# A change to a kernel

A Trainium2 kernel in raw Bass. Each change is traced through the code before it is run; then its result is given, and at the end why.

## The inputs

From the reference program:

~~~python
D_MODEL = 1024
BATCH = 1
SEQ = 1024
DEPTH = 2
DEC_BATCH = 8
DEC_SEQ = 8
PAST_LEN = 1024
PAGE_SIZE = 128
HEAD_DIM = 64
A_HEADS = 16
A_KV_HEADS = 4
A_GROUP = A_HEADS // A_KV_HEADS
A_WINDOW = 128
A_Q_W = A_HEADS * HEAD_DIM
A_KV_W = A_KV_HEADS * HEAD_DIM
A_QKV_WIDTH = A_Q_W + 2 * A_KV_W
B_SLOTS = 8
B_PATTERNS = ((128, 1), (512, 4), (2048, 16))
B_N_GROUPS = len(B_PATTERNS)
B_HEADS = B_N_GROUPS * B_SLOTS
B_MAX_WINDOW = max(w for w, _ in B_PATTERNS)
D_FF = -(-8 * D_MODEL // (3 * 256)) * 256
N_A_LAYERS = DEPTH // 2
N_B_LAYERS = DEPTH - N_A_LAYERS
BLOCK = 128
EPS = 1e-6
NEG = -1e30
kernel_name = 'yoco_swa_sink_dilated_decode_step'
_drawn_inputs = setup_inputs
def setup_inputs(seed: int = 0) -> dict:
    key = jax.random.key(seed)
    ks = jax.random.split(key, 18)
    wa = min(A_WINDOW, PAST_LEN)
    wb = min(B_MAX_WINDOW, PAST_LEN)
    def nrm(k, shape, scale=1.0):
        return scale * jax.random.normal(k, shape, jnp.float32)
    return {
        'x_prompt': nrm(ks[0], (BATCH, SEQ, D_MODEL)),
        'x_sample': nrm(ks[1], (DEC_BATCH, DEC_SEQ, D_MODEL)),
        'cache_a_k': nrm(ks[2], (N_A_LAYERS, DEC_BATCH, wa, A_KV_HEADS, HEAD_DIM)),
        'cache_a_v': nrm(ks[3], (N_A_LAYERS, DEC_BATCH, wa, A_KV_HEADS, HEAD_DIM)),
        'cache_b_k': nrm(ks[4], (DEC_BATCH, wb, B_SLOTS, HEAD_DIM)),
        'cache_b_v': nrm(ks[5], (DEC_BATCH, wb, B_SLOTS, HEAD_DIM)),
        'g_attn': 1.0 + nrm(ks[6], (DEPTH, D_MODEL), 0.05),
        'g_ffn': 1.0 + nrm(ks[7], (DEPTH, D_MODEL), 0.05),
        'w_qkv_a': nrm(ks[8], (N_A_LAYERS, D_MODEL, A_QKV_WIDTH), D_MODEL ** -0.5),
        'sinks_a': nrm(ks[9], (N_A_LAYERS, A_HEADS), 0.5),
        'w_o_a': nrm(ks[10], (N_A_LAYERS, A_Q_W, D_MODEL), A_Q_W ** -0.5),
        'g_kv': 1.0 + nrm(ks[11], (D_MODEL,), 0.05),
        'w_kv_s': nrm(ks[12], (D_MODEL, 2 * B_SLOTS * HEAD_DIM), D_MODEL ** -0.5),
        'w_q_b': nrm(ks[13], (N_B_LAYERS, D_MODEL, B_HEADS * HEAD_DIM), D_MODEL ** -0.5),
        'w_o_b': nrm(ks[14], (N_B_LAYERS, B_SLOTS * HEAD_DIM, D_MODEL), (B_SLOTS * HEAD_DIM) ** -0.5),
        'w_gate_up': nrm(ks[15], (DEPTH, D_MODEL, 2 * D_FF), D_MODEL ** -0.5),
        'w_down': nrm(ks[16], (DEPTH, D_FF, D_MODEL), D_FF ** -0.5),
        'g_final': 1.0 + nrm(ks[17], (D_MODEL,), 0.05),
    }
def setup_inputs(seed=0):
    import zlib
    import numpy as np
    out = dict(_drawn_inputs(seed))
    spreads = {}
    factors = {}
    for name, (base, spread) in spreads.items():
        noise = np.random.default_rng([zlib.crc32(name.encode()), seed]).standard_normal(out[name].shape)
        drawn = base * np.exp(spread * noise) if base else spread * noise
        out[name] = __import__('jax').numpy.asarray(drawn.astype(out[name].dtype))
    for name, factor in factors.items():
        out[name] = (out[name] * factor).astype(out[name].dtype)
    return out
~~~

## The kernel

This version passes the check below. Parts that the changes do not touch are left out, as marked.

~~~python
import numpy as np
import concourse.bass as bass
from concourse import mybir
from concourse.alu_op_type import AluOpType as ALU
F32 = mybir.dt.float32
F32R = mybir.dt.float32r
ACT = mybir.ActivationFunctionType
P = 128
DM = 1024
SEQ = 1024
NEWB, NEWT = 8, 8
NEW = NEWB * NEWT
TOK = SEQ + NEW
KT = DM // P
HD = 64
A_HEADS, A_KV, A_GRP = 16, 4, 4
# ... lines 17 to 24 left out
SCALE = HD ** -0.5
UNSCALE = 1.0 / SCALE
CH = ((0, 384), (384, 384), (768, TOK - 768))
MT = -(-TOK // P)
# ... lines 29 to 44 left out
class Plan:
    def __init__(self):
        self.first, self.groups, self.count, self.depth, self.order = {}, {}, {}, {}, []
# ... lines 48 to 56 left out
    def end(self, name):
        return self.first[name] + self.count[name]
    def next(self, name):
        at = self.order.index(name) + 1
# ... lines 61 to 63 left out
PLAN = Plan()
def program(nc, t):
    from contextlib import ExitStack
    ctx = ExitStack()
    with ctx:
        base = [16512]
        def at(name, shape, off, dt=F32):
            return nc.alloc_sbuf_tensor_at(name, shape, dt, offset=off)
# ... lines 72 to 76 left out
        XT = at("XT", [P, KT * TOK], take(KT * W4))
        o_xh, o_xl = take(KT * W4 + 256), take(KT * W4 + 256)
        XH = at("XH", [P, KT * TOK + 64], o_xh, F32R)
        XL = at("XL", [P, KT * TOK + 64], o_xl, F32R)
        o_raw, o_wh, o_wl = take(8192), take(8192), take(8192)
        RAW = at("RAW", [P, 2, KT * P], o_raw)
        WH = at("WH", [P, 2, KT * P], o_wh, F32R)
        WL = at("WL", [P, 2, KT * P], o_wl, F32R)
        IDN = at("IDN", [P, P], take(512))
# ... lines 86 to 93 left out
        SM = at("SM", [P, 96], take(384))
        R = base[0]
        assert R + 80000 <= 229344, R
        HH = at("HH", [P, FCH[0] * TOK], R, F32R)
        HL = at("HL", [P, FCH[0] * TOK], R + FCH[0] * W4, F32R)
        GT = at("GT", [P, TOK], R + 52224)
        HT = at("HT", [P, TOK], R + 56576)
        SQ = at("SQ", [P, 2, TOK], R + 60928)
        RB = at("RB", [P, TOK], R + 71680)
        SQS = at("SQS", [P, MT * P], R + 76032)
        YT = at("YT", [P, KT, TOK], R)
        QA = at("QA", [P, 2, SEQ], R)
        KA = at("KA", [P, 2 * TOK], R + 8192)
        VA = at("VA", [P, MT, 256], R + 16896)
# ... lines 108 to 124 stand in the diff
        KNB = at("KNB", [P, 4, NEW], R + 68608)
        VNB = at("VNB", [P, 512], R + 69632)
        VST = at("VST", [P, MT, 512], R)
        WH2 = at("WH2", [P, 2, KT * P], R + 18432, F32R)
        WL2 = at("WL2", [P, 2, KT * P], R + 26624, F32R)
        VG = [at("VG0", [P, 8, 512], o_xh), at("VG1", [P, 8, 512], o_xh + 16384)]
        KP = [at("KP4", [P, 4 * SEQ], o_xl), at("KP16", [P, 4 * SEQ], o_xl + 16384)]
        TAB = [at("TAB1", [P, 8, 256], o_raw), at("TAB4", [P, 8, 256], R), at("TAB16", [P, 8, P], R + 8192)]
        UST = [at("UST0", [P, UROW], o_xh + 32768), at("UST1", [P, UROW], o_xl + 32768)]
        KC = at("KC", [P, 2, 4, KEPT], R + 12288)
        VC = at("VC", [P, 2, 6, 512], R + 36864)
        SQN = at("SQN", [P, NG, 4, 32], o_xl)
        TSB = at("TSB", [P, R16 + R4 + R1], o_xl + 1536)
        TSN = at("TSN", [P, NG, NEW], R + 79872)
        TSW = at("TSW", [P, NG, 120], o_xl + 6144)
        PSB = at("PSB", [P, 2, SCOLS], o_xl + 7584)
        PTS = at("PTS", [P, 7, P], o_xl + 18336)
        OM = at("OM", [P, 512], o_xl + 21920)
        OS = at("OS", [P, P], o_xl + 34400)
        PNB = at("PNB", [P, KEPT + NEW], o_xl + 23968)
        MG = [at("MG0", [P, NG, UROW], o_xl + 27296), at("MG1", [P, NG, UROW], R)]
# ... lines 146 to 152 stand in the diff
            kc0 kc1 vc0 vc1 tsb sb_tab sb_stage sb_zero sb_s sb_ttr sb_exp sb_p sb_tr sb_evA sb_evD sb_pv sb_os sb_otr sb_oh sb_ol
            turn mg0 mg1 m_min m_d m_w m_sum m_c m_add m_om m_tr m_hi m_lo rows_out copies""".split()
        S = {n: ctx.enter_context(nc.semaphore("s_" + n)) for n in names}
        xin = [ctx.enter_context(nc.semaphore(f"s_xin{k}")) for k in range(KT)]
        block = ctx.enter_context(nc.Block())
        ds = bass.ds
        def bank_parts(j):
            return ((PS[:, 3 * j:3 * j + 2, 0:384], 0, 768), (PS[:, 3 * j + 2:3 * j + 3, 0:CH[2][1]], 768, CH[2][1]))
        def like(ap, j_cols):
            return ap.rearrange("p (c n) -> p c n", c=2 if j_cols == 768 else 1)
        def loop(eng, lo, hi, body):
            if hi - lo == 1:
                body(lo)
            elif hi > lo:
                with eng.Fori(lo, hi, 1) as i:
                    body(i)
        def groups_done(eng, name):
            for j in range(2):
                eng.wait_ge(S[f"free{j}"], PLAN.groups[name] + PLAN.count[name] // 2)
# ... lines 172 to 185 left out
        def store_u(sp, body0, dst, g, lo=0, hi=4):
# ... lines 187 to 197 left out
            loop(sp, lo, hi, body)
        def store_q(n, j, r):
            q = QB[:, n * SEQ:(n + 1) * SEQ].rearrange("p (r i) -> p r i", r=r)
            for c, w in ((0, 384), (1, 384), (2, 256)):
                src = PS[:, 3 * j + c, 0:w].rearrange("p (i r) -> p r i", r=r)
# ... lines 203 to 214 stand in the diff
            if g == 1:
                return lambda u, first: P if u < 4 else 256
            return lambda u, first: P
        def v_bank(which, m):
            return (6, 7, 0, 1, 2, 3, 4, 5)[(m + MT * (which == 2)) % 8]
        def v_phase(eng, s, which, dst, is_act):
            for m in range(0 if is_act else 1, MT, 2):
                if m == MT - 1:
                    eng.wait_ge(S["slab"], s + 2)
                else:
                    eng.wait_ge(S["vps"], (MT - 1) * which + m + 1)
                if is_act:
                    nc.scalar.activation(dst(m), PS[:, v_bank(which, m), 0:256], ACT.Copy, scale=RST[:, m:m + 1]).then_inc(S["vev_act"], 1)
# ... lines 228 to 234 left out
        def _(sp):
            def slab(s, j, nk, src):
                if not (isinstance(s, int) and s < 2):
                    sp.wait_ge(S["wh"], s - 1)
                    sp.wait_ge(S["wl"], s - 1)
                sp.dma_start(RAW[:, j, 0:nk * P], src).then_inc(S[f"raw{j}"], 16)
            def slabs(name, w, skip=0, upto=None):
                s0, n, nk = PLAN.first[name], PLAN.count[name], PLAN.depth[name]
                def pair(i):
                    for j in range(2):
                        src = w[2 * i + j] if isinstance(i, int) else w[ds(2 * i + j, 1)].rearrange("a p n -> (a p) n")
                        slab(s0 + 2 * i + j, j, nk, src)
                loop(sp, skip, n // 2 if upto is None else upto, pair)
            sp.dma_start(GAIN[:], t["gains"]).then_inc(S["gain"], 16)
            slabs("kA", t["w_kA"])
            for k in range(KT):
                sp.dma_start(XT[:, k * TOK:(k + 1) * TOK], t["xT"][k]).then_inc(xin[k], 16)
            sp.dma_start(IDN[:], t["ident"]).then_inc(S["const"], 16)
            slabs("vA", t["w_vA"])
            sp.dma_start(TABA[:], t["tabA"]).then_inc(S["tabA"], 16)
            sp.dma_start(SINK[:], t["sinks"]).then_inc(S["tabA"], 16)
# ... lines 256 to 264 stand in the diff
            for k in range(KT):
                sp.wait_ge(S["ohi"], k + 1)
                sp.wait_ge(S["olo"], k + 1)
                sp.dma_start(XT[:, k * TOK:(k + 1) * TOK], t["xT"][k]).then_inc(xin[k], 16)
            slabs("oA", t["w_oA"], 1)
# ... lines 270 to 276 left out
            sp.wait_ge(S["wl"], PLAN.end("qB"))
            sp.dma_start(TAB[0][:], t["tabB1"]).then_inc(S["tab1"], 16)
            sp.wait_ge(S["slab"], PLAN.end("qB"))
            sp.wait_ge(S["vst_out"], 32)
            vrow = t["bv"]
            sp.dma_start(VG[0][:], vrow[0:SEQ].rearrange("(n p) d -> p n d", p=P)).then_inc(S["vg0"], 16)
# ... lines 283 to 313 left out
            def merge_load(b, j):
                src = t["u"][:, ds(b * P, P), :].rearrange("g p d -> p g d")
# ... lines 316 to 347 left out
        def _(pool):
# ... lines 349 to 352 left out
            def scale(name, gain, lo=0, hi=None):
# ... lines 354 to 379 left out
            groups_done(pool, "kA")
            ka = KA[:].rearrange("p (a n) -> p a n", a=2)
            pool.dma_start(t["akT"], ka[:, :, SEQ - P:TOK]).then_inc(S["rows_out"], 16)
            pool.wait_ge(S["vev_act"], 5)
            pool.wait_ge(S["vev_dve"], 4)
            pool.dma_start(t["avN"][0:P], VA[:, 7, :]).then_inc(S["rows_out"], 16)
            pool.dma_start(t["avN"][P:P + NEW], VA[0:NEW, 8, :]).then_inc(S["rows_out"], 16)
# ... lines 387 to 398 stand in the diff
            for c in range(len(FCH)):
                scale(f"gu0{c}", 1)
            scale("kB", 2)
            scale("vB", 2)
            scale("qB", 3, 0, 1)
            groups_done(pool, "kB")
# ... lines 405 to 408 left out
            pool.dma_start(t["bv"][0:SEQ].rearrange("(n p) d -> p n d", p=P), VST[:, 0:8, :]).then_inc(S["vst_out"], 16)
            pool.dma_start(t["bv"][SEQ:TOK], VST[0:NEW, 8, :]).then_inc(S["vst_out"], 16)
# ... lines 411 to 417 left out
            def reorder(p, x):
                r = PATTERNS[1 + x][1]
                nc.gpsimd.tensor_copy(KP[x][:, ds(p * SEQ, SEQ)].rearrange("p (r i) -> p r i", r=r),
                                      KB[:, ds(p * SEQ, SEQ)].rearrange("p (i r) -> p r i", r=r)).then_inc(S["kperm"], 1)
# ... lines 422 to 431 left out
            pool.wait_ge(S["slab"], PLAN.end("qB"))
# ... lines 433 to 439 left out
            def sample(b, first, merged=None):
# ... lines 441 to 444 left out
                for kk in range(2):
                    src = QNB[64 * kk:64 * kk + 64, :, ds(b * NEWT, NEWT)]
                    dst = SQN[64 * kk:64 * kk + 64, :, :, 8 * kk:8 * kk + 8].rearrange("p g a n -> p (g a) n")
                    nc.gpsimd.tensor_copy(dst, src).then_inc(S["sb_stage"], 1)
# ... lines 449 to 482 left out
        def _(act):
            def split_hi(name, x, j, to=WH, after=2):
# ... lines 485 to 491 left out
                nc.scalar.copy(to[:, j, 0:nk * P], RAW[:, j, 0:nk * P]).then_inc(S["wh"], 1)
            def t_phase(name, evac, prefetch=True):
                s0, n = PLAN.first[name], PLAN.count[name]
                def pair(i, last=False):
                    for j in range(2):
                        if not last:
                            split_hi(name, 2 * i + j + 2, j)
                        elif prefetch and PLAN.next(name):
                            split_hi(PLAN.next(name), j, j)
                        if evac:
                            evac(i, j, s0 + 2 * i + j)
                loop(act, 0, n // 2 - 1, pair)
                pair(n // 2 - 1, True)
# ... lines 505 to 507 left out
            def squares(norm, k, j):
# ... lines 509 to 511 left out
                nc.scalar.activation(SQ[:, j, :], XT[:, ds(k * TOK, TOK)], ACT.Square).then_inc(S["sq"], 1)
            def high(k):
                nc.scalar.copy(XH[:, ds(k * TOK, TOK)], XT[:, ds(k * TOK, TOK)]).then_inc(S["xh"], 1)
            def after_o(norm, name):
                act.wait_ge(S["slab"], PLAN.end(name))
                for k in range(KT - 1):
                    high(k)
                act.wait_ge(S["free1"], PLAN.groups[name] + KT // 2)
                high(KT - 1)
                squares(norm, KT - 1, 1)
            def roots(norm, columns=False):
                for c, (a, w) in enumerate(CH):
                    act.wait_ge(S["sums"], PLAN_S[norm] + c + 1)
                    nc.scalar.activation(RB[:, a:a + w], PS[:, 6 + c % 2, 0:w], ACT.Sqrt, bias=EPSB[:],
                                         scale=1.0 / DM).then_inc(S["std"], 1)
                if columns:
                    act.wait_ge(S["sums"], PLAN_S[norm] + 4)
                    nc.scalar.activation(STD[:], PS[:, 7, 0:MT], ACT.Sqrt, bias=EPSB[:], scale=1.0 / DM).then_inc(S["std"], 1)
# ... lines 530 to 532 left out
                high(k)
                squares(0, k, k % 2)
            act.wait_ge(S["eps"], 1)
            roots(0, True)
            t_phase("kA", None)
# ... lines 538 to 575 stand in the diff
                    act.wait_ge(S["ttr"], U + 1)
                    for kk in range(2):
                        h = 2 * u + kk
                        ins = nc.scalar.activation(SB[:, u % 4, kk, 0:w], SB[:, u % 4, kk, 0:w], ACT.Exp,
                                                   bias=SM[:, h:h + 1], scale=-1.0, accum_out=SM[:, 16 + h:17 + h])
                    ins.then_inc(S["exp"], 1)
                def evac(i, u, w):
# ... lines 583 to 586 left out
                    nc.scalar.copy(PT[:, 1, 0:2 * w], PS[:, 3, 0:2 * w]).then_inc(S["pev1"], 1)
# ... lines 588 to 601 left out
                loop(act, 1 + peel, n_bodies, lambda i: body(i, i - 1))
                body(n_bodies, n_bodies - 1, cur=False)
            act.wait_ge(S["tsa"], 32)
            for b in range(NEWB):
# ... lines 606 to 620 stand in the diff
                def evac(i, j, s):
                    k = 2 * i + j
                    if not split and isinstance(k, int) and k == KT - 1:
                        return
                    act.wait_ge(S[f"free{j}"], PLAN.groups[name] + i + 1)
# ... lines 626 to 629 left out
            t_phase("oA", evac_sq(1, "oA"))
            after_o(1, "oA")
            roots(1)
            act.wait_ge(S["rows_out"], 48)
            def ffn(l):
                for c, nf in enumerate(FCH):
                    h0, fill0 = PLAN_H[l][c], PLAN.groups[f"gu{l}{c}"]
                    def evac_gu(i, j, s, h0=h0, fill0=fill0):
# ... lines 638 to 640 left out
                        else:
                            act.wait_ge(S["free1"], fill0 + i + 1)
                            nc.scalar.copy(HH[:, ds(i * TOK, TOK)], HT[:]).then_inc(S["hh"], 1)
                    t_phase(f"gu{l}{c}", evac_gu)
                    if c == len(FCH) - 1:
                        t_phase(f"dn{l}{c}", evac_sq(2 + 2 * l, f"dn{l}{c}", split=l == 0))
                        if l == 1:
                            act.wait_ge(S["free1"], PLAN.groups[f"dn{l}{c}"] + KT // 2)
# ... lines 649 to 662 left out
            act.wait_ge(S["slab"], PLAN.end("qB"))
            for g in range(NG):
                attention(32 * g, 4, int(g == 0), widths_b(g), None)
            def sample(b, j):
                act.wait_ge(S["sb_ttr"], 4 * b + 4)
                nc.scalar.activation(PSB[:, j, :], PSB[:, j, :], ACT.Exp, bias=SM[:, 3:4], scale=-1.0,
                                     accum_out=SM[:, 8:9]).then_inc(S["sb_exp"], 1)
# ... lines 670 to 677 left out
            def sample_out(b):
# ... lines 679 to 683 left out
                for kk in range(2):
                    src = PS[64 * kk:64 * kk + 64, 2, 0:P].rearrange("p (a n) -> p a n", a=4)[:, :, 8 * kk:8 * kk + 8]
# ... lines 686 to 722 left out
        def _(dve):
# ... lines 724 to 727 left out
            def t_phase(name, evac, prefetch=True, peel=False):
                s0, n, nk = PLAN.first[name], PLAN.count[name], PLAN.depth[name]
                def pair(i, last=False):
                    for j in range(2):
                        s = s0 + 2 * i + j
                        if not last:
                            split_lo(s + 2, j, nk)
                        elif prefetch and PLAN.next_depth(name):
                            split_lo(s + 2, j, PLAN.next_depth(name))
                        if evac:
                            evac(i, j, s)
                if peel:
                    pair(0)
                loop(dve, int(peel), n // 2 - 1, pair)
                pair(n // 2 - 1, True)
# ... lines 743 to 793 left out
            def attention(units0, n_bodies, peel, widths, table, loaded, init, stats, stats_read, norm, extra):
                first_of_all = lambda i: i == 0 and units0 == 0
                def scores(i, u, w):
# ... lines 797 to 804 left out
                    for kk in range(2):
                        h = 2 * u + kk
                        ins = nc.vector.tensor_tensor_reduce(
                            out=SB[:, u % 4, kk, 0:w], in0=PS[:, u % 2, kk * w:(kk + 1) * w], in1=table(u, kk, w),
                            scale=-SCALE, scalar=init(h), op0=ALU.add, op1=ALU.min, accum_out=SM[:, h:h + 1])
# ... lines 810 to 838 left out
                loop(dve, 1 + peel, n_bodies, lambda i: body(i, i - 1))
                body(n_bodies, n_bodies - 1, cur=False)
            def queries_a(s):
                j = s % 2
                dve.wait_ge(S["slab"], PLAN.first["qA"] + s + 1)
                for off, w in ((0, 384), (384, 384), (768, 256)):
# ... lines 845 to 908 stand in the diff
            nc.vector.reciprocal(SM[:, 48:56], SM[:, 40:48]).then_inc(S["sa_p"], 1)
            dve.wait_ge(S["sa_p"], 2)
            nc.vector.tensor_tensor(PSA[:], PSA[:], SM[:, 48:56].unsqueeze(2).to_broadcast([P, NEWB, 192]),
# ... lines 912 to 922 stand in the diff
            def add_residual(n, j, s, reloaded=False):
                dve.wait_ge(S["slab"], s + 1)
                if reloaded:
                    for k in (n,) if isinstance(n, int) else range(2, KT):
                        dve.wait_ge(xin[k], 32)
                for ps, off, w in bank_parts(j):
                    x = like(XT[:, ds(n * TOK + off, w)], w)
# ... lines 930 to 942 left out
            def after_o(norm, name):
                dve.wait_ge(S["slab"], PLAN.end(name))
# ... lines 945 to 955 left out
            def ffn(l):
                for c, nf in enumerate(FCH):
                    h0, fill0 = PLAN_H[l][c], PLAN.groups[f"gu{l}{c}"]
                    def evac_gu(i, j, s, h0=h0, fill0=fill0):
                        dve.wait_ge(S["slab"], s + 1)
# ... lines 961 to 1025 left out
            def sample(b, j):
# ... lines 1027 to 1032 left out
                for bank, c0, w, tab, off in segs:
                    nc.vector.tensor_tensor_reduce(out=PSB[:, j, off:off + w], in0=PS[:, bank, c0:c0 + w], in1=tab,
                                                   scale=-SCALE, scalar=1e38 if n == 0 else SM[:, n - 1:n], op0=ALU.add,
# ... lines 1036 to 1068 left out
            def sums(b, j):
# ... lines 1070 to 1091 left out
            def sample_out(b):
                for kk in range(2):
                    dve.wait_ge(S["sb_oh"], 2 * b + kk + 1)
                    src = PS[64 * kk:64 * kk + 64, 2, 0:P].rearrange("p (a n) -> p a n", a=4)[:, :, 8 * kk:8 * kk + 8]
# ... lines 1096 to 1133 left out
        def _(pe):
            mm = nc.tensor.matmul
            def tiles(x, first=0):
                return lambda k, a, n: x[:, (k + first) * TOK + a:(k + first) * TOK + a + n]
            def slab(s, j, nk, hi, lo, fill, operand):
                pe.wait_ge(S["wl"], s + 1)
                if not (isinstance(fill, int) and fill == 0):
                    pe.wait_ge(S[f"free{j}"], fill)
                for k in range(nk):
                    if operand:
                        operand(k)
                    for n, (w, x) in enumerate(((WH, hi), (WH, lo), (WL, hi))):
                        for c, (a, width) in enumerate(CH):
                            ins = mm(PS[:, 3 * j + c, 0:width], w[:, j, k * P:(k + 1) * P], x(k, a, width),
                                     start=(k == 0 and n == 0), stop=(k == nk - 1 and n == 2))
                ins.then_inc(S["slab"], 1)
            def t_phase(name, hi, lo, operand, norm=None, columns=False):
                s0, n, nk, g0 = PLAN.first[name], PLAN.count[name], PLAN.depth[name], PLAN.groups[name]
                def pair(i):
                    for j in range(2):
                        slab(s0 + 2 * i + j, j, nk, hi, lo, g0 + i, operand)
                        if norm is not None and isinstance(i, int) and i + j == 0:
                            sums(norm, columns)
                if norm is not None:
                    pair(0)
                loop(pe, 0 if norm is None else 1, n // 2, pair)
            def sums(norm, columns=False):
# ... lines 1161 to 1195 left out
            XHT, XLT = tiles(XH), tiles(XL)
# ... lines 1197 to 1253 left out
            def dense_a(s, k):
                j, first = s % 2, PLAN.first["qA"]
                if k == 0:
                    pe.wait_ge(S["wl"], first + s + 1)
                for n, (w, x) in enumerate(((WH, XH), (WH, XL), (WL, XH))):
                    for c, (a, width) in enumerate(CH):
                        if k == 0 and n == 0 and s:
                            if c < 2:
                                pe.wait_ge(S["qev"], 3 * (s - 1) + c + 1)
                            else:
                                pe.wait_ge(S[f"free{1 - j}"], PLAN.groups["qA"] + (s - 1) // 2 + 1)
                        ins = mm(PS[:, c, 0:width], w[:, j, k * P:(k + 1) * P], x[:, k * TOK + a:k * TOK + a + width],
# ... lines 1266 to 1283 stand in the diff
                for kk in range(2):
                    for c in range(w // P):
# ... lines 1286 to 1349 stand in the diff
                    norm = 1 + 2 * l if c == 0 else None
                    t_phase(f"gu{l}{c}", XHT, XLT, xn_ready(norm) if c == 0 else None, norm)
                    t_phase(f"dn{l}{c}", tiles(HH), tiles(HL), lambda k: pe.wait_ge(S["hx"], h0 + k + 1))
            ffn(0)
            t_phase("kB", XHT, XLT, xn_ready(2), 2, True)
# ... lines 1355 to 1357 left out
            t_phase("qB", XHT, XLT, None)
            groups_done(pe, "qB")
            def keys_b(g):
                src = KB if g == 0 else KP[g - 1]
# ... lines 1362 to 1474 left out
def host_tables():
# ... lines 1476 to 1493 left out
    new = (w >= 0) & (w < 8) & (dn >= 0)
# ... lines 1495 to 1513 left out
def kernel(**inputs):
# ... lines 1515 to 1571 left out
    new = lambda z: z[P:].reshape(NEWB, NEWT, A_KV, HD)
# ... lines 1573 to 1576 left out
~~~

## The check

Each version is built for the chip and then run in the instruction-level simulator with its race detector on. The run must end, and the outputs must be finite and agree with the reference within bounds. A version can fail by a data race, a semaphore race, a deadlock, NaN or inf, wrong values, a read of memory that it has not written, or a refusal by the build. The simulator fills memory that was never written with NaN and refuses most reads of bytes that still belong to an earlier tile. The race detector takes semaphore waits and drains, with what follows from them, as order. Queue order serves between TensorE's matmuls and transposes, except in the row-tile case below; on another engine it does not order a compute instruction's write after an earlier compute instruction's read, whatever the distance. It also counts as data races, when nothing orders them, two engines on one PSUM bank and 32-partition quadrant, reads included; two matmuls from different row tiles of one tiling mode into one bank and quadrant; and two Pool instructions in which different Q7 cores both read or both write the same 16 partitions, the cores being counted from each operand's start partition. A wait on an engine's compute instruction covers its earlier compute instructions. Most reads of SBUF or PSUM bytes last written under another tensor's name are refused, padding included.

## Change 1, to the kernel above

~~~diff
--- before.py
+++ after.py
@@ -108,17 +108,17 @@
         TABA = at("TABA", [P, 16, 256], R + 26112)
         QNA = at("QNA", [P, 8, NEW], R + 42496)
         QNS = at("QNS", [P, 2, NEWB, 32], R + 44544)
-        SA = at("SA", [P, 4, 2, 260], R + 46592)
-        PA = at("PA", [P, 2, 512], R + 54912)
+        SA = at("SA", [P, 6, 2, 260], R + 46592)
+        PA = at("PA", [P, 2, 512], R + 59072)
         STG = at("STG", [P, 16, P], R + 71680)
         SB = at("SB", [P, 4, 2, 256], o_wh)
         PT = at("PT", [P, 2, 512], o_wl)
         KCA = at("KCA", [P, NEWB, 2, P], R + 26112)
-        VCA = at("VCA", [P, NEWB, 256], R + 59008)
+        VCA = at("VCA", [P, NEWB, 256], R + 63168)
         PSA = at("PSA", [P, NEWB, 192], R + 46592)
-        PTA = at("PTA", [P, NEWB, P], R + 54912)
+        PTA = at("PTA", [P, NEWB, P], R + 59072)
         PTN = at("PTN", [P, NEWB, P], R + 34304)
-        TSA = at("TSA", [P, P + 120], R + 67200)
+        TSA = at("TSA", [P, P + 120], R + 76032)
         QB = at("QB", [P, 12 * SEQ], R)
         KB = at("KB", [P, 4 * SEQ], R + 49152)
         QNB = at("QNB", [P, 12, NEW], R + 65536)
@@ -146,7 +146,7 @@
         PS = ctx.enter_context(nc.psum_tensor("PS", [P, 8, 512], F32))
         names = """raw0 raw1 wh wl slab free0 free1 vps vev_act vev_dve const ones gain pad
             sq sqs sums std rb eps xh xn silu gt yg yp yt yout scaled hh hx
-            qev a_score a_ttr a_exp a_rl a_norm a_tr a_pev0 a_pev1 a_pv a_out ohi olo xre
+            qev a_free a_score a_ttr a_exp a_rl a_norm a_tr a_pev0 a_pev1 a_pv a_out ohi olo xre
             stage clear score ttr exp tr pev0 pev1 pv stat onorm0 onorm1
             tabA nsink tab1 tab4 tab16 kperm vnew vst_out vg0 vg1 ust0 ust1
             cA tsa sa_q sa_s sa_ttr sa_exp sa_es sa_p sa_tr sa_evA sa_evD sa_pv sa_out sa_outlo
@@ -203,12 +203,13 @@
                 rb = RB[:, 384 * c:384 * c + w].rearrange("p (i r) -> p r i", r=r)
                 nc.vector.tensor_tensor(q[:, :, 384 * c // r:(384 * c + w) // r], src, rb, ALU.mult)
             nc.vector.tensor_tensor(QNB[:, n, :], PS[:, 3 * j + 2, 256:320], RB[:, SEQ:TOK], ALU.mult).then_inc(S[f"free{j}"], 1)
-        UNITS = 64
-        TR_LAG, PV_LAG_A = 3, 4
+        STEPS = 32
+        TR_LAG, PV_LAG_A = 2, 3
         def width_a(U):
             return P if U % 8 == 0 else 256
-        def split_at(U, at):
-            return 2 + U // 8 if U % 8 == at and U < 64 else None
+        def split_at(s, at):
+            return 2 + s // 4 if s % 4 == at and s < STEPS else None
+        OUT_AT = {25: (0, 1), 26: (2, 3), 27: (4,), 28: (5,), 31: (6,), 34: (7,)}
         def widths_b(g):
             if g == 0:
                 return lambda u, first: P if first and u < 4 else 256
@@ -256,9 +257,10 @@
             slabs("qA", t["w_qA"])
             sp.wait_ge(S["sqs"], KT)
             sp.dma_start(VCA[:], t["av_in"].rearrange("b k d -> k b d")).then_inc(S["cA"], 16)
+            sp.wait_ge(S["sums"], 4)
             sp.dma_start(TSA[:], t["tabSA"]).then_inc(S["tsa"], 16)
             sp.dma_start(SINKS[:, 0:1], t["sinkS"]).then_inc(S["tsa"], 16)
-            sp.wait_ge(S["a_ttr"], UNITS // 2)
+            sp.wait_ge(S["a_ttr"], STEPS)
             for a in range(2):
                 sp.dma_start(KCA[:, :, a, :], t["ak_in"].rearrange("b (a p) k -> a p b k", a=2)[a]).then_inc(S["cA"], 16)
             slabs("oA", t["w_oA"], 0, 1)
@@ -387,12 +389,12 @@
             for x in (2, 3):
                 scale_one("qA", x, 0)
             def weigh(U):
-                w, b = width_a(U), U % 4
+                w, b = width_a(U), U % 6
                 pool.wait_ge(S["a_rl"], U + 1)
                 p = SA[:, b, :, 256 - w:256]
-                nc.gpsimd.tensor_tensor(p, p, SM[:, 16 + 2 * b:18 + 2 * b].unsqueeze(2).to_broadcast([P, 2, w]),
+                nc.gpsimd.tensor_tensor(p, p, SM[:, 24 + 2 * b:26 + 2 * b].unsqueeze(2).to_broadcast([P, 2, w]),
                                         ALU.mult).then_inc(S["a_norm"], 1)
-            for U in range(UNITS):
+            for U in range(2 * STEPS):
                 weigh(U)
                 if U % 8 == 5 and U // 8 < 4:
                     scale_one("qA", 4 + U // 8, 0)
@@ -538,38 +540,44 @@
             act.wait_ge(S["rb"], 4)
             v_phase(act, PLAN.first["vA"], 0, lambda m: VA[:, m, :], True)
             start("qA")
-            def split_a(U):
-                x = split_at(U, 1)
+            def split_a(s):
+                x = split_at(s, 0)
                 if x is not None:
                     split_hi(*(("qA", x, x % 2) if x < 8 else ("oA", x - 8, x % 2)))
             def exp_a(U):
-                w, b = width_a(U), U % 4
+                w, b = width_a(U), U % 6
                 act.wait_ge(S["a_ttr"], U + 1)
                 for kk in range(2):
                     h = 2 * b + kk
                     ins = nc.scalar.activation(SA[:, b, kk, 256 - w:257], SA[:, b, kk, 256 - w:257], ACT.Exp,
-                                               bias=SM[:, h:h + 1], scale=-1.0, accum_out=SM[:, 8 + h:9 + h])
+                                               bias=SM[:, h:h + 1], scale=-1.0, accum_out=SM[:, 12 + h:13 + h])
                 ins.then_inc(S["a_exp"], 1)
-            def probs_a(V):
-                act.wait_ge(S["a_tr"], V + 1)
-                if V >= 2:
-                    act.wait_ge(S["a_pv"], V - 1)
-                w = width_a(V)
-                nc.scalar.copy(PA[:, 1, 0:2 * w], PS[:, 5, 0:2 * w]).then_inc(S["a_pev1"], 1)
+            def probs_a(p):
+                act.wait_ge(S["a_tr"], 2 * p + 2)
+                if p:
+                    act.wait_ge(S["a_pv"], p)
+                nc.scalar.copy(PA[:, 1, :], PS[:, 5, :]).then_inc(S["a_pev1"], 1)
             def out_a(n):
-                act.wait_ge(S["a_pv"], 4 * n + 4)
+                act.wait_ge(S["a_pv"], 2 * n + 2)
                 at = (n // 2) * TOK + 512 * (n % 2)
                 nc.scalar.copy(XT[:, at:at + 512], PS[:, 6 + n % 2, :]).then_inc(S["a_out"], 1)
-            for U in range(UNITS + PV_LAG_A):
-                V = U - TR_LAG
-                if 0 <= V < UNITS and V % 2 == 1:
-                    probs_a(V)
-                if U < UNITS:
-                    exp_a(U)
-                split_a(U)
-                V = U - PV_LAG_A
-                if V >= 0 and V % 4 == 3:
-                    out_a(V // 4)
+            def out_hi(k):
+                if k < KT - 1:
+                    act.wait_ge(S["a_free"], k + 1)
+                else:
+                    act.wait_ge(S["slab"], PLAN.end("qA"))
+                nc.scalar.copy(XH[:, k * TOK:k * TOK + SEQ], XT[:, k * TOK:k * TOK + SEQ]).then_inc(S["ohi"], 1)
+            for s in range(STEPS + PV_LAG_A):
+                if s < STEPS:
+                    exp_a(2 * s)
+                    exp_a(2 * s + 1)
+                if 0 <= s - TR_LAG < STEPS:
+                    probs_a(s - TR_LAG)
+                if s >= PV_LAG_A and (s - PV_LAG_A) % 2 == 1:
+                    out_a((s - PV_LAG_A) // 2)
+                split_a(s)
+                for k in OUT_AT.get(s, ()):
+                    out_hi(k)
             def attention(units0, n_bodies, peel, widths, finish):
                 def exp_unit(i, u, w):
                     U = units0 + 8 * i + u
@@ -606,15 +614,14 @@
                 act.wait_ge(S["sa_ttr"], 2 * b + 2)
                 nc.scalar.activation(PSA[:, b, :], PSA[:, b, :], ACT.Exp, bias=SM[:, b:b + 1], scale=-1.0,
                                      accum_out=SM[:, 16 + b:17 + b]).then_inc(S["sa_exp"], 1)
-                nc.scalar.copy(XH[:, b * TOK:b * TOK + SEQ], XT[:, b * TOK:b * TOK + SEQ]).then_inc(S["ohi"], 1)
             nc.scalar.activation(SM[:, 32:40], SM[:, 0:8], ACT.Exp, bias=SINKS[:, 0:1]).then_inc(S["sa_es"], 1)
             for q in range(2):
                 act.wait_ge(S["sa_tr"], q + 1)
-                nc.scalar.copy(PTA[:, 4 * q:4 * q + 4, :], PS[:, 2 + q, :].rearrange("p (b n) -> p b n", b=4)).then_inc(S["sa_evA"], 1)
+                nc.scalar.copy(PTA[:, 4 * q:4 * q + 4, :], PS[:, (2, 5)[q], :].rearrange("p (b n) -> p b n", b=4)).then_inc(S["sa_evA"], 1)
             for a in range(2):
                 act.wait_ge(S["sa_pv"], a + 1)
                 for kk in range(2):
-                    src = PS[64 * kk:64 * kk + 64, 6 + a, :].rearrange("p (b k g i) -> p k g b i", b=8, k=2, g=4)[:, kk]
+                    src = PS[64 * kk:64 * kk + 64, (2, 5)[a], :].rearrange("p (b k g i) -> p k g b i", b=8, k=2, g=4)[:, kk]
                     dst = XH[64 * kk:64 * kk + 64, 0:KT * TOK].rearrange("p (k n) -> p k n", k=KT)[:, 4 * a:4 * a + 4, SEQ:TOK]
                     nc.scalar.copy(dst.rearrange("p g (b i) -> p g b i", b=8), src).then_inc(S["sa_out"], 1)
             def evac_sq(norm, name, split=False):
@@ -845,64 +852,78 @@
                     times_rms(QA[:, j, off:off + w], 0, off, w).then_inc(S["qev"], 1)
                 times_rms(QNA[:, s, :], 0, SEQ, NEW).then_inc(S[f"free{j}"], 1)
             def scores_a(U):
-                w, b, u = width_a(U), U % 4, U // 8
-                dve.wait_ge(S["a_score"], U + 1)
-                if U >= 4:
-                    dve.wait_ge(S["a_tr"], U - 3)
+                w, b, u = width_a(U), U % 6, U // 8
+                dve.wait_ge(S["a_score"], U // 2 + 1)
+                if U >= 6:
+                    dve.wait_ge(S["a_tr"], U - 5)
                 nc.vector.tensor_copy(SA[:, b, :, 256:257], NSINK[:, 2 * u:2 * u + 2].unsqueeze(2))
                 dve.sem_inc(S["turn"], 1)
+                e = 256 * (U % 2) + 256
                 for kk in range(2):
                     h = 2 * b + kk
                     ins = nc.vector.tensor_tensor_reduce(
-                        out=SA[:, b, kk, 256 - w:256], in0=PS[:, 3 + kk, 256 - w:256], in1=TABA[:, 2 * u + kk, 256 - w:256],
+                        out=SA[:, b, kk, 256 - w:256], in0=PS[:, 3 + kk, e - w:e], in1=TABA[:, 2 * u + kk, 256 - w:256],
                         scale=-SCALE, scalar=NSINK[:, 2 * u + kk:2 * u + kk + 1], op0=ALU.add, op1=ALU.min,
                         accum_out=SM[:, h:h + 1])
                 ins.then_inc(S["a_ttr"], 1)
-            def sums_a(V):
-                b = V % 4
-                dve.wait_ge(S["a_exp"], V + 1)
-                nc.vector.reciprocal(SM[:, 16 + 2 * b:18 + 2 * b], SM[:, 8 + 2 * b:10 + 2 * b]).then_inc(S["a_rl"], 1)
-            def probs_a(V):
-                dve.wait_ge(S["a_tr"], V + 1)
-                if V >= 2:
-                    dve.wait_ge(S["a_pv"], V - 1)
-                w = width_a(V)
+            def sums_a(U):
+                b = U % 6
+                dve.wait_ge(S["a_exp"], U + 1)
+                nc.vector.reciprocal(SM[:, 24 + 2 * b:26 + 2 * b], SM[:, 12 + 2 * b:14 + 2 * b]).then_inc(S["a_rl"], 1)
+            def probs_a(p):
+                dve.wait_ge(S["a_tr"], 2 * p + 1)
+                if p:
+                    dve.wait_ge(S["a_pv"], p)
+                w = width_a(2 * p)
                 nc.vector.tensor_copy(PA[:, 0, 0:2 * w], PS[:, 5, 0:2 * w]).then_inc(S["a_pev0"], 1)
+            def out_lo(k):
+                dve.wait_ge(S["ohi"], k + 1)
+                nc.vector.tensor_tensor(XL[:, k * TOK:k * TOK + SEQ], XT[:, k * TOK:k * TOK + SEQ],
+                                        XH[:, k * TOK:k * TOK + SEQ].bitcast(F32), ALU.subtract).then_inc(S["olo"], 1)
+            def queries_new():
+                for a in range(2):
+                    nc.vector.tensor_copy(QNS[:, a].rearrange("p b (g i) -> p b g i", g=4),
+                                          QNA[:, 4 * a:4 * a + 4, :].rearrange("p g (b i) -> p b g i", b=NEWB)).then_inc(S["sa_q"], 1)
             dve.wait_ge(S["tabA"], 32)
             nc.vector.tensor_scalar(NSINK[:], SINK[:], -1.0, None, ALU.mult).then_inc(S["nsink"], 1)
             dve.wait_ge(S["nsink"], 1)
-            for U in range(UNITS + PV_LAG_A):
-                if U % 8 == 0 and U < UNITS:
-                    queries_a(U // 8)
-                V = U - TR_LAG
-                if 0 <= V < UNITS and V % 2 == 0:
-                    probs_a(V)
-                if U < UNITS:
-                    scores_a(U)
-                if 0 < U <= UNITS:
-                    sums_a(U - 1)
-                x = split_at(U, 2)
+            for s in range(STEPS + PV_LAG_A):
+                if s % 4 == 0 and s < STEPS:
+                    queries_a(s // 4)
+                dense = s < STEPS - 4
+                if not dense and 0 <= s - TR_LAG < STEPS:
+                    probs_a(s - TR_LAG)
+                if 0 < s <= STEPS:
+                    sums_a(2 * s - 1)
+                if s < STEPS:
+                    scores_a(2 * s)
+                    scores_a(2 * s + 1)
+                if dense and s >= TR_LAG:
+                    probs_a(s - TR_LAG)
+                if s < STEPS:
+                    sums_a(2 * s)
+                x = split_at(s, 1)
                 if x is not None:
                     split_lo(PLAN.first["qA"] + x, x % 2, KT)
+                if s == STEPS - 4:
+                    queries_new()
+                for k in OUT_AT.get(s - 1, ()):
+                    out_lo(k)
             dve.wait_ge(S["tsa"], 32)
             nc.vector.tensor_scalar(SINKS[:, 1:2], SINKS[:, 0:1], -1.0, None, ALU.mult).then_inc(S["nsink"], 1)
             dve.wait_ge(S["nsink"], 2)
-            for a in range(2):
-                nc.vector.tensor_copy(QNS[:, a].rearrange("p b (g i) -> p b g i", g=4),
-                                      QNA[:, 4 * a:4 * a + 4, :].rearrange("p g (b i) -> p b g i", b=NEWB)).then_inc(S["sa_q"], 1)
             for b in range(NEWB):
                 dve.wait_ge(S["sa_s"], b + 1)
-                nc.vector.tensor_tensor_reduce(out=PSA[:, b, 0:P], in0=PS[:, b % 2, 0:P], in1=TSA[:, 0:P], scale=-SCALE,
+                nc.vector.tensor_tensor_reduce(out=PSA[:, b, 0:P], in0=PS[:, 6 + b % 2, 0:P], in1=TSA[:, 0:P], scale=-SCALE,
                                                scalar=SINKS[:, 1:2], op0=ALU.add, op1=ALU.min,
                                                accum_out=SM[:, 8 + b:9 + b]).then_inc(S["sa_ttr"], 1)
                 dve.wait_ge(S["sa_ttr"], 2 * b + 1)
                 w0 = P + 56 - 8 * b
-                nc.vector.tensor_tensor_reduce(out=PSA[:, b, P:192], in0=PS[:, b % 2, P:192], in1=TSA[:, w0:w0 + 64],
+                nc.vector.tensor_tensor_reduce(out=PSA[:, b, P:192], in0=PS[:, 6 + b % 2, P:192], in1=TSA[:, w0:w0 + 64],
                                                scale=-SCALE, scalar=SM[:, 8 + b:9 + b], op0=ALU.add, op1=ALU.min,
                                                accum_out=SM[:, b:b + 1]).then_inc(S["sa_ttr"], 1)
-                dve.wait_ge(S["ohi"], b + 1)
-                nc.vector.tensor_tensor(XL[:, b * TOK:b * TOK + SEQ], XT[:, b * TOK:b * TOK + SEQ],
-                                        XH[:, b * TOK:b * TOK + SEQ].bitcast(F32), ALU.subtract).then_inc(S["olo"], 1)
+                if b == 1:
+                    out_lo(KT - 1)
             dve.wait_ge(S["sa_es"], 1)
             nc.vector.tensor_tensor(SM[:, 40:48], SM[:, 16:24], SM[:, 32:40], ALU.add).then_inc(S["sa_p"], 1)
             dve.wait_ge(S["sa_p"], 1)
@@ -912,11 +933,11 @@
                                     ALU.mult).then_inc(S["sa_p"], 1)
             for q in range(2):
                 dve.wait_ge(S["sa_tr"], 3 + q)
-                nc.vector.tensor_copy(PTN[0:64, 4 * q:4 * q + 4, :], PS[0:64, 4 + q, :].rearrange("p (b n) -> p b n", b=4)).then_inc(S["sa_evD"], 1)
+                nc.vector.tensor_copy(PTN[0:64, 4 * q:4 * q + 4, :], PS[0:64, 6 + q, :].rearrange("p (b n) -> p b n", b=4)).then_inc(S["sa_evD"], 1)
             for a in range(2):
                 for kk in range(2):
                     dve.wait_ge(S["sa_out"], 2 * a + kk + 1)
-                    src = PS[64 * kk:64 * kk + 64, 6 + a, :].rearrange("p (b k g i) -> p k g b i", b=8, k=2, g=4)[:, kk]
+                    src = PS[64 * kk:64 * kk + 64, (2, 5)[a], :].rearrange("p (b k g i) -> p k g b i", b=8, k=2, g=4)[:, kk]
                     xh, xl = (X[64 * kk:64 * kk + 64, 0:KT * TOK].rearrange("p (k n) -> p k n", k=KT)[:, 4 * a:4 * a + 4, SEQ:TOK]
                               .rearrange("p g (b i) -> p g b i", b=8) for X in (XH, XL))
                     nc.vector.tensor_tensor(xl, src, xh.bitcast(F32), ALU.subtract).then_inc(S["sa_outlo"], 1)
@@ -1266,18 +1287,22 @@
                                  start=(k == 0 and n == 0), stop=(k == KT - 1 and n == 2))
                 if k == KT - 1:
                     ins.then_inc(S["slab"], 1)
-            def scores_a(U):
-                w, u, i = width_a(U), U // 8, U % 8
-                pe.wait_ge(S["qev"], 3 * u + min(i // 3, 2) + 1)
-                if U:
-                    pe.wait_ge(S["a_ttr"], U)
-                at = (u // 4) * TOK + (i + 1) * P - w
-                for kk in range(2):
-                    r = slice(64 * kk, 64 * kk + 64)
-                    ins = mm(PS[:, 3 + kk, 256 - w:256], QA[r, u % 2, i * P:(i + 1) * P], KA[r, at:at + w], start=True, stop=True)
+                elif s == KT - 1:
+                    ins.then_inc(S["a_free"], 1)
+            def scores_a(s):
+                u = s // 4
+                pe.wait_ge(S["qev"], 3 * u + min((2 * s % 8 + 1) // 3, 2) + 1)
+                if s:
+                    pe.wait_ge(S["a_ttr"], 2 * s)
+                for U in (2 * s, 2 * s + 1):
+                    w, i = width_a(U), U % 8
+                    at, e = (u // 4) * TOK + (i + 1) * P - w, 256 * (U % 2) + 256
+                    for kk in range(2):
+                        r = slice(64 * kk, 64 * kk + 64)
+                        ins = mm(PS[:, 3 + kk, e - w:e], QA[r, u % 2, i * P:(i + 1) * P], KA[r, at:at + w], start=True, stop=True)
                 ins.then_inc(S["a_score"], 1)
             def transposes_a(V):
-                w, b = width_a(V), V % 4
+                w, b, p = width_a(V), V % 6, V // 2
                 pe.wait_ge(S["a_norm"], V + 1)
                 if V:
                     pe.wait_ge(S[f"a_pev{(V - 1) % 2}"], (V - 1) // 2 + 1)
@@ -1286,64 +1311,108 @@
                         o = kk * w + c * P
                         ins = nc.tensor.transpose(PS[:, 5, o:o + P], SA[:, b, kk, 256 - w + c * P:256 - w + (c + 1) * P], IDN[:])
                 ins.then_inc(S["a_tr"], 1)
-            def values_a(V):
-                w, u, i, n = width_a(V), V // 8, V % 8, V // 4
-                pe.wait_ge(S[f"a_pev{V % 2}"], V // 2 + 1)
-                if V % 4 == 0 and n >= 2:
+            def values_a(p):
+                u, n = p // 4, p // 2
+                for x in range(2):
+                    pe.wait_ge(S[f"a_pev{x}"], p + 1)
+                if p % 2 == 0 and n >= 2:
                     pe.wait_ge(S["a_out"], n - 1)
-                m = i + 1 - w // P
-                for c in range(w // P):
-                    for kk in range(2):
-                        d = (2 * (u // 4) + kk) * HD
-                        ins = mm(PS[64 * kk:64 * kk + 64, 6 + n % 2, (V % 4) * P:(V % 4 + 1) * P], VA[:, m + c, d:d + HD],
-                                 PA[:, V % 2, kk * w + c * P:kk * w + (c + 1) * P], start=(c == 0), stop=(c == w // P - 1))
+                for V in (2 * p, 2 * p + 1):
+                    w, i = width_a(V), V % 8
+                    m = i + 1 - w // P
+                    for c in range(w // P):
+                        for kk in range(2):
+                            d = (2 * (u // 4) + kk) * HD
+                            ins = mm(PS[64 * kk:64 * kk + 64, 6 + n % 2, (V % 4) * P:(V % 4 + 1) * P], VA[:, m + c, d:d + HD],
+                                     PA[:, V % 2, kk * w + c * P:kk * w + (c + 1) * P], start=(c == 0), stop=(c == w // P - 1))
                 ins.then_inc(S["a_pv"], 1)
             pe.wait_ge(S["vev_act"], 3)
             pe.wait_ge(S["vev_dve"], 2)
             for k in range(KT):
                 dense_a(0, k)
             v_read(1)
-            for U in range(UNITS + PV_LAG_A):
-                if 0 <= U - TR_LAG < UNITS:
-                    transposes_a(U - TR_LAG)
-                if 0 <= U - PV_LAG_A:
-                    values_a(U - PV_LAG_A)
-                if U < UNITS:
-                    scores_a(U)
-                if U < UNITS - 8:
-                    dense_a(U // 8 + 1, U % 8)
-            pe.wait_ge(S["cA"], 48)
-            pe.wait_ge(S["sa_q"], 2)
-            for b in range(NEWB):
+            for s in range(STEPS + PV_LAG_A):
+                dense, p = s < STEPS - 4, s - TR_LAG
+                if not dense and p < STEPS:
+                    transposes_a(2 * p)
+                if s >= PV_LAG_A:
+                    values_a(s - PV_LAG_A)
+                if s < STEPS:
+                    scores_a(s)
+                if dense:
+                    dense_a(s // 4 + 1, 2 * (s % 4))
+                    if p >= 0:
+                        transposes_a(2 * p)
+                    dense_a(s // 4 + 1, 2 * (s % 4) + 1)
+                if 0 <= p < STEPS:
+                    transposes_a(2 * p + 1)
+            def sample_scores_a(b):
                 if b >= 2:
                     pe.wait_ge(S["sa_ttr"], 2 * b - 2)
                 for a in range(2):
                     for kk in range(2):
                         r, o = slice(64 * kk, 64 * kk + 64), 32 * (2 * a + kk)
                         q = QNS[r, a, b, :]
-                        mm(PS[o:o + 32, b % 2, 0:P], q, KCA[r, b, a, :], start=True, stop=True)
-                        ins = mm(PS[o:o + 32, b % 2, P:192], q, KA[r, a * TOK + SEQ:(a + 1) * TOK], start=True, stop=True)
+                        mm(PS[o:o + 32, 6 + b % 2, 0:P], q, KCA[r, b, a, :], start=True, stop=True)
+                        ins = mm(PS[o:o + 32, 6 + b % 2, P:192], q, KA[r, a * TOK + SEQ:(a + 1) * TOK], start=True, stop=True)
                 ins.then_inc(S["sa_s"], 1)
-            pe.wait_ge(S["sa_p"], 3)
-            for q in range(2):
-                for b in range(4):
-                    ins = nc.tensor.transpose(PS[:, 2 + q, b * P:(b + 1) * P], PSA[:, 4 * q + b, 0:P], IDN[:])
-                ins.then_inc(S["sa_tr"], 1)
-            for q in range(2):
-                for b in range(4):
-                    ins = nc.tensor.transpose(PS[0:64, 4 + q, b * P:(b + 1) * P], PSA[:, 4 * q + b, P:192], IDN[:])
-                ins.then_inc(S["sa_tr"], 1)
-            pe.wait_ge(S["sa_evA"], 2)
-            pe.wait_ge(S["sa_evD"], 2)
+            def sample_transposes_a(new):
+                pe.wait_ge(S["sa_p"], 3)
+                for q in range(2):
+                    for b in range(4):
+                        if new:
+                            ins = nc.tensor.transpose(PS[0:64, 6 + q, b * P:(b + 1) * P], PSA[:, 4 * q + b, P:192], IDN[:])
+                        else:
+                            ins = nc.tensor.transpose(PS[:, (2, 5)[q], b * P:(b + 1) * P], PSA[:, 4 * q + b, 0:P], IDN[:])
+                    ins.then_inc(S["sa_tr"], 1)
+            def sample_values_a():
+                pe.wait_ge(S["sa_evA"], 2)
+                pe.wait_ge(S["sa_evD"], 2)
+                for a in range(2):
+                    for b in range(NEWB):
+                        mm(PS[:, (2, 5)[a], b * 64:(b + 1) * 64], VCA[:, b, a * P:(a + 1) * P], PTA[:, b, a * 64:(a + 1) * 64],
+                           start=(b == 0), stop=False)
+                for a in range(2):
+                    for b in range(NEWB):
+                        ins = mm(PS[:, (2, 5)[a], b * 64:(b + 1) * 64], VA[0:NEW, 8, a * P:(a + 1) * P],
+                                 PTN[0:NEW, b, a * 64:(a + 1) * 64], start=False, stop=(b == NEWB - 1))
+                    ins.then_inc(S["sa_pv"], 1)
+            def dense_o(j, k, chunks):
+                for n, (w, x) in enumerate(((WH, XH), (WH, XL), (WL, XH))):
+                    for c in chunks:
+                        a, width = CH[c]
+                        ins = mm(PS[:, 3 * j + c, 0:width], w[:, j, k * P:(k + 1) * P], x[:, k * TOK + a:k * TOK + a + width],
+                                 start=(k == 0 and n == 0), stop=(k == KT - 1 and n == 2))
+                return ins
+            groups_done(pe, "qA")
+            pe.wait_ge(S["a_ttr"], 2 * STEPS)
+            pe.wait_ge(S["cA"], 48)
+            pe.wait_ge(S["sa_q"], 2)
             pe.wait_ge(S["a_out"], 16)
-            for a in range(2):
-                for b in range(NEWB):
-                    o = PS[:, 6 + a, b * 64:(b + 1) * 64]
-                    mm(o, VCA[:, b, a * P:(a + 1) * P], PTA[:, b, a * 64:(a + 1) * 64], start=True, stop=False)
-                    ins = mm(o, VA[0:NEW, 8, a * P:(a + 1) * P], PTN[0:NEW, b, a * 64:(a + 1) * 64], start=False, stop=True)
-                ins.then_inc(S["sa_pv"], 1)
+            sample_scores_a(0)
+            sample_scores_a(1)
+            for j in range(2):
+                pe.wait_ge(S["wl"], PLAN.first["oA"] + j + 1)
+                for k in range(KT):
+                    at = KT * j + k
+                    if 2 <= at < 8:
+                        sample_scores_a(at)
+                    if at in (11, 12):
+                        sample_transposes_a(at == 12)
+                    if at == 15:
+                        sample_values_a()
+                    if j == 0:
+                        pe.wait_ge(S["olo"], k + 1)
+                    dense_o(j, k, (0, 1))
             pe.wait_ge(S["sa_outlo"], 4)
-            t_phase("oA", XHT, XLT, lambda k: pe.wait_ge(S["olo"], k + 1))
+            for j in range(2):
+                for k in range(KT):
+                    ins = dense_o(j, k, (2,))
+                ins.then_inc(S["slab"], 1)
+            def rest_o(i):
+                for j in range(2):
+                    slab(PLAN.first["oA"] + 2 * i + j, j, KT, XHT, XLT, PLAN.groups["oA"] + i, None)
+            loop(pe, 1, 4, rest_o)
             def ffn(l):
                 for c, nf in enumerate(FCH):
                     h0 = PLAN_H[l][c]
~~~

### Trace

1. Hunks in order.
   - Layout: SA goes to 6 slots. PA, PTA, VCA and TSA move.
   - Semaphores: `a_free` is added.
   - Constants: STEPS=32, lags 2 and 3, the `OUT_AT` table.
   - SP: TSA load behind `sums>=4`; KCA load behind `a_ttr>=32`.
   - Pool: `weigh` uses slot U%6 and SM 24..35.
   - ACT: paired steps, `out_hi` inside the loop, sample banks (2,5).
   - DVE: paired steps, `out_lo`, `queries_new`, sample banks 6/7.
   - PE: paired scores in banks 3/4, transposes inside the dense work, sample work inside the first oA pair, that pair's chunk 2 later.

2. Layout, offsets from R.
   - SA: 6·2·260·4 = 12480, so 46592..59072. PA is 59072..63168, VCA 63168..71360, TSA 76032..77024.
   - RB is 71680..76032, so VCA and TSA miss it.
   - VCA lies over SQ (60928..69632), as its old place did, and keeps `sqs>=KT`.
   - TSA lies over SQS. The new `sp.wait_ge(S["sums"], 4)` is the columns threshold that `roots` uses, so PE has read SQS by then.
   - KCA is 26112..34304, TABA heads 0 to 7. `a_ttr>=32` means u<4 is finished. These places are disjoint or ordered.

3. SM columns: min 0..11, sum 12..23, reciprocal 24..35. Does reuse six units later race?
   - DVE `scores_a(U)` waits `a_tr>=U-5`, so unit U-6 is transposed, which follows from its exp, reciprocal and weigh.
   - ACT's sum write for U follows `a_ttr>=U+1`, issued after the old reciprocal on DVE.
   - Sample columns 32..39 overlap reciprocals 32..35. ACT reaches them through `sa_ttr`, after PE consumed `a_norm`. Ordered.

4. Score banks. Step s writes columns 0..255 (even unit) and 256..511 (odd) of banks 3 and 4.
   - Row half kk always goes to bank 3+kk, so two row tiles do not share a bank.
   - PE waits `a_ttr>=2s`; DVE waits `a_score>=U//2+1`. For s=0 the counts are 0 and 1; for s=31, 62 and 32.
   - `qev` for odd units 1, 3, 5, 7 needs chunks 0, 1, 1, 2; chunks end at query tiles 2, 5 and 7. Correct.

5. Is there a cycle? Step 10 has p=8.
   - PE: values 7, scores 10, dense, transpose 16, dense, transpose 17. Transpose 16 needs `a_pev1>=8` from ACT step 9. Transpose 17 needs `a_pev0>=9` from DVE `probs_a(8)`, which waits only for `a_tr>=17` and `a_pv>=8`, both issued before it.
   - DVE `scores_a(21)` wants `a_tr>=16`, met in step 9.
   - Tail, step 28: PE transposes 52 first, and DVE runs `probs_a(26)` before its sums and scores. They agree.
   - `a_out>=n-1`, needed at PE step 2n+3, comes from ACT step 2n. No cycle.

6. `queries_new` at s=28 reads QNA[7], which DVE wrote in the same step. Is that read ordered? `sums_a(56)` sits between them and waits `a_exp>=57`. That exp waited `a_ttr>=57`, a DVE instruction after the QNA write, and a wait on it covers the earlier ones. The round trip closes this.

7. `out_hi(k)` overwrites XH[k]. `a_free` rises for dense_a(7,0..6), in steps 24 to 27, and k=7 uses the slab count. XH reads are therefore finished. `out_lo` follows `ohi`, after the same PE reads of XL.

8. Is the source of `out_hi(k)` ready? It reads XT[k], written by `out_a(2k)` and `out_a(2k+1)` on ACT itself. `out_a(n)` runs in step 2n+4.
   - k=0,1 in step 25: last write in step 10.
   - k=5 in step 28: `out_a(11)` in step 26. ACT's exp 54 and 55 follow in step 27, DVE waits for them before ttr 56, and ACT waits for that. Ordered by a round trip.
   - k=6 in step 31: `out_a(13)` in step 30. In step 31 ACT waits `a_ttr` 63 and 64, `a_tr` 60 and `a_pv` 29. DVE's step-31 ttr follows exp 61, issued on ACT before `out_a(13)`. No wait covers the copy; several instructions lie between.
   - k=7 in step 34: `out_a(15)` is in step 34, since (34-3)=31 is odd and 31//2=15. `split_a(34)` gives None. `out_hi(7)` comes next, and its only wait is `act.wait_ge(S["slab"], PLAN.end("qA"))`, a PE count reached in step 27.

9. So `nc.scalar.copy(XT[:, at:at + 512], PS[:, 7, :])` with at=7·TOK+512 is directly followed by a ScalarE read of XT[7·TOK : 7·TOK+1024]. `a_out` reaches 16 on the first; ACT never waits on it. Does issue order serve? The Trainium skill's Vector page says the drain does not make a same-engine read-after-write safe: with no semaphore between two consecutive ops the tail is read stale, and it reports the like for a ScalarE accumulator output used by the next op. The exempt engine in the check is TensorE only.

10. Did the removed block have an order here? The old XH copy for b followed `act.wait_ge(S["sa_ttr"], 2 * b + 2)`. DVE waited `ohi>=1` at b=0, an ACT instruction after `out_a(15)`, before the ttrs of later b. By b=7 the old read of XT[7] was covered. The moved copy no longer follows that wait. The same file waits on its own engine elsewhere: `nsink`, `sa_ttr` at 2b+1, `sa_p`.

11. Remaining sample work.
    - PE waits `a_out>=16` before using banks 6/7, and `a_ttr>=64` before dense_o uses banks 3/4. `groups_done(pe, "qA")` covers banks 0..2, and the last values waits cover bank 5.
    - Scores 0 and 1 precede dense_o. DVE gives `olo` 8 at b=1, before PE needs it at k=7. `sa_p>=3` at position 11 needs scores up to 7, issued at position 7. No cycle.
    - Values in banks 2 and 5 use start only at b=0, clearing all four quadrants. The later first touches overwrite and the VA pass adds. Right.
    - dense_o chunks 0 and 1 read columns below 768. ACT writes columns 1024 and up, and chunk 2 waits `sa_outlo>=4`.
    - Transposes count `sa_tr` 1, 2 then 3, 4, matching both readers. PTA overwrites PA after PE's reads, through `sa_tr`.

12. Weighing. Layout, counts, banks and progress hold. The fault is the unordered ScalarE write then read of XT, adjacent for k=7 and looser for k=6. It is present on every schedule, since no chain reaches it. The detector should report it before any stale value is compared. The remaining doubt is whether it treats same-engine write-then-read as ordered. Forecast: a data race on XT.

Verdict before the run: it fails with a data race (chance of passing: 24 in 100).

### Result

The version failed with a data race.

~~~text
RaceCondition: Single-core race (core 0)
READ(XT_49) without proper synchronization with prior op WRITE(XT_49) which is Activation instruction #212, but this READ is only synchronized with Activation instructions through #211.
Prior Instruction I-2453 : ACT TensorCopy wait:S[s_a_pv]>=28 out=[dt.float32@XT_49_set+7040:[[8704, 128], [1, 512]]] in=[dt.float32@PS_set+3584:[[4096, 128], [1, 512]]]  update:S[s_a_out]++1
Current Instruction I-2464 : ACT TensorCopy wait:S[s_a_free]>=7 out=[dt.float32r@XH_50_set+6528:[[8768, 128], [1, 1024]]] in=[dt.float32@XT_49_set+6528:[[8704, 128], [1, 1024]]]  update:S[s_ohi]++1
~~~

## Trying a fix

Step 8 found this for k=6. The WRITE is `out_a(13)`: `s_a_pv`>=28, XT at 6528+512=7040. The READ is `out_hi(6)`: `s_a_free`>=7, ACT covered only through #211. Steps 9 and 12 give k=7 the same fault. Both need a completion wait on `a_out`.

~~~diff
--- before.py
+++ after.py
@@ -563,4 +563,5 @@
                 nc.scalar.copy(XT[:, at:at + 512], PS[:, 6 + n % 2, :]).then_inc(S["a_out"], 1)
             def out_hi(k):
+                act.wait_ge(S["a_out"], 2 * k + 2)
                 if k < KT - 1:
                     act.wait_ge(S["a_free"], k + 1)
~~~

The two halves of XT[k] come from `out_a(2k)` and `out_a(2k+1)`, so `a_out` at 2k+2 covers both; k=6 waits for 14 and k=7 for 16. Those copies stand earlier in ACT's own order, so no cycle arises. For k=5, `out_a(12)` may already raise the count past 12, but it follows the counted increments. A fault elsewhere in the moved sample work could still be hidden; the recount of its banks and SM columns found none. Chance of passing: 80 in 100.

The patched version passed the check.

The run confirms that `a_out` at 2k+2 orders the XT reads; it was not run on a chip. The patch cures the fault for k=6 and k=7. For k from 0 to 5 the trace's order already held, so the wait adds none there. What it gives up is that `out_hi(6)` and `out_hi(7)` may no longer start before `out_a(13)` and `out_a(15)` complete. The patch leaves the sample work where change 1 put it.

## Why change 1 failed

The rule comes from the check's text: queue order serves between TensorE instructions only, so a ScalarE read of XT needs a wait, direct or through other engines, that reaches the last ScalarE write, or a drain. Before the change, `sa_ttr` at 2b+2 with DVE's `ohi` waits supplied it.

On a chip the harm is unclear. The Trainium skill's Vector page reports stale tails between consecutive VectorE ops. At k=6 five ACT instructions intervene, at k=7 none.

The trace in hindsight. Step 8 decided it for k=6, and step 9 found the adjacent k=7 pair. The report stops at k=6, so no run reported the k=7 pair. By the code it is also unordered in the failing version, and the patched version has the wait for both. The doubt in step 12, whether the detector accepts same-engine write-then-read, is settled: it does not. The k=5 round trip of step 8 fits a first report at k=6.

To carry over. When a copy is moved out of a block whose cross-engine waits covered its source, check that some wait, chain of waits or drain still reaches the last write of that source, even when the same engine made it; the check's text lets queue order serve only between TensorE instructions. A wait that frees the destination need not, as `a_free` at k=6 does not here.
